# A change to a kernel

A Trainium2 kernel in Tile. Each change is traced through the code before it is run; then its result is given, and at the end why.

## The inputs

From the reference program:

~~~python
D_MODEL = 2048
BATCH = 1
SEQ = 1024
DEPTH = 1
D_MIX = D_MODEL
RET_HEAD_DIM = 128
RET_HEADS = (D_MIX // 2) // RET_HEAD_DIM
RET_WIDTH = RET_HEADS * RET_HEAD_DIM
RET_CHUNK = 128
RET_THETA = 10000.0
RET_DECAY_BASE = 5
GN_EPS = 1e-5
ATT_HEAD_DIM = 128
ATT_HEADS = (D_MIX - RET_WIDTH) // ATT_HEAD_DIM
ATT_KV_HEADS = 2
ATT_WIDTH = ATT_HEADS * ATT_HEAD_DIM
ATT_KV_WIDTH = ATT_KV_HEADS * ATT_HEAD_DIM
WINDOW = 128
ATT_BLOCK = 128
ROPE_THETA = 500000.0
ROPE_DIMS = ATT_HEAD_DIM // 4
NORM_EPS = 1e-6
MASK_VALUE = -1e30
D_IN_PROJ = 4 * RET_WIDTH + 2 * ATT_WIDTH + 2 * ATT_KV_WIDTH
kernel_name = "hybrid_retention_window_gqa_block"
_drawn_inputs = setup_inputs
def setup_inputs(seed: int = 0) -> dict:
    key = jax.random.key(seed)
    ks = jax.random.split(key, 10)
    x = jax.random.normal(ks[0], (BATCH, SEQ, D_MODEL), jnp.float32)
    w_in = jax.random.normal(ks[1], (DEPTH, D_MODEL, D_IN_PROJ), jnp.float32) * (D_MODEL ** -0.5)
    w_out = jax.random.normal(ks[2], (DEPTH, D_MIX, D_MODEL), jnp.float32) * (D_MIX ** -0.5)
    norm_w = 1.0 + 0.01 * jax.random.normal(ks[3], (DEPTH, D_MODEL), jnp.float32)
    exps = RET_DECAY_BASE + jnp.arange(RET_HEADS, dtype=jnp.float32)
    base_logit = jnp.log(2.0 ** exps - 1.0)
    decay_fwd = base_logit[None] + 0.01 * jax.random.normal(ks[4], (DEPTH, RET_HEADS), jnp.float32)
    decay_bwd = base_logit[None] + 0.01 * jax.random.normal(ks[5], (DEPTH, RET_HEADS), jnp.float32)
    gn_w = 1.0 + 0.01 * jax.random.normal(ks[6], (DEPTH, RET_WIDTH), jnp.float32)
    gn_b = 0.01 * jax.random.normal(ks[7], (DEPTH, RET_WIDTH), jnp.float32)
    sink = jax.random.normal(ks[8], (DEPTH, ATT_HEADS), jnp.float32)
    final_norm_w = 1.0 + 0.01 * jax.random.normal(ks[9], (D_MODEL,), jnp.float32)
    return {"x": x, "w_in": w_in, "w_out": w_out, "norm_w": norm_w,
            "decay_fwd": decay_fwd, "decay_bwd": decay_bwd, "gn_w": gn_w, "gn_b": gn_b,
            "sink": sink, "final_norm_w": final_norm_w}
def setup_inputs(seed=0):
    import zlib
    import numpy as np
    out = dict(_drawn_inputs(seed))
    spreads = {}
    factors = {'norm_w': 7.269, 'gn_w': 8.0, 'gn_b': 8.0, 'sink': 8.0, 'final_norm_w': 5.569}
    for name, (base, spread) in spreads.items():
        noise = np.random.default_rng([zlib.crc32(name.encode()), seed]).standard_normal(out[name].shape)
        drawn = base * np.exp(spread * noise) if base else spread * noise
        out[name] = __import__('jax').numpy.asarray(drawn.astype(out[name].dtype))
    for name, factor in factors.items():
        out[name] = (out[name] * factor).astype(out[name].dtype)
    return out
~~~

## The kernel

This version passes the check below. Parts that the changes do not touch are left out, as marked.

~~~python
from collections import deque
from contextlib import ExitStack
from functools import partial
import concourse.bass as bass
import concourse.tile as tile
from concourse import mybir
from concourse.masks import make_identity
from concourse._compat import with_exitstack
F32 = mybir.dt.float32
F32R = mybir.dt.float32r
BF16 = mybir.dt.bfloat16
AF = mybir.ActivationFunctionType
# ... lines 13 to 15 left out
DRAM = bass.MemoryType.DRAM
P = 128
S = 1024
D = 2048
KT = D // P
NT = S // P
HALF = 512
RH = 8
AH = 8
KVH = 2
GN_EPS = 1e-5
NORM_EPS = 1e-6
SCALE = float(P) ** -0.5
# ... lines 29 to 45 stand in the diff
    ctx: ExitStack,
    tc: tile.TileContext,
    x, w_in, w_out, norm_w, decay_fwd, decay_bwd, gn_w, gn_b, sink, final_norm_w,
    rot_r, rot_a, dist_f, dist_b, steps, band,
    out,
):
    nc = tc.nc
    x, w_in, w_out, out = x[0], w_in[0], w_out[0], out[0]
    const = ctx.enter_context(tc.tile_pool(name="const", bufs=1))
    dram = ctx.enter_context(tc.tile_pool(name="dram", bufs=1, space=DRAM))
    psp = ctx.enter_context(tc.tile_pool(name="psp", bufs=4, space=PSUM))
    def right(name):
        return tc.tile_pool(name=name, bufs=1, reuse_waits="tile", side="right")
    def pj():
        return psp.tile([P, HALF], F32, name="pj", tag="pj", bufs=4)
    def ax():
        return psp.tile([P, HALF], F32, name="ax", tag="ax", bufs=4)
    def low(dst, src, high):
        nc.vector.tensor_tensor(out=dst, in0=src, in1=high.bitcast(F32), op=ALU.subtract)
    def split(dst_h, dst_l, src):
        nc.scalar.copy(out=dst_h, in_=src)
        low(dst_l, src, dst_h)
    def add(dst, a, b):
        nc.vector.tensor_tensor(out=dst, in0=a, in1=b, op=ALU.add)
    def sub(dst, a, b):
        nc.vector.tensor_tensor(out=dst, in0=a, in1=b, op=ALU.subtract)
    def mm3(po, aH, aL, bH, bL, first=True, last=True, **kw):
        nc.tensor.matmul(po, aH, bH, start=first, stop=False, **kw)
        nc.tensor.matmul(po, aH, bL, start=False, stop=False, **kw)
        nc.tensor.matmul(po, aL, bH, start=False, stop=last, **kw)
    def blk(i, n=1):
        return slice(i * P, (i + n) * P)
    def half(i):
        return slice(i * HALF, (i + 1) * HALF)
    def chunks(t):
        return t.rearrange("p (c e) -> p c e", e=P)
    ctx.enter_context(tc.manual_schedule(engines={mybir.EngineType.PE}))
    jobs = []
    def start(job):
        if next(job, True) is None:
            jobs.append(job)
    def tick():
        jobs[:] = [j for j in jobs if next(j, True) is None]
    def idle(n):
        for _ in range(n):
            yield
    def together(*parts):
        parts = list(parts)
        while parts:
            parts = [p for p in parts if next(p, True) is None]
            yield
# ... lines 97 to 112 stand in the diff
    def ct():
        return wp.tile([P, HALF], F32, name="ct", tag="ct", bufs=8)
    def operand(src):
# ... lines 116 to 142 stand in the diff
        put(1, b11)
        yield
        put(2, b21)
        yield
        t1, t2 = tmp(), tmp()
        sub(t1, b12, b11)
        sub(t2, b22, t1)
        put(6, t2)
        yield
        put(5, t1)
        yield
        sub(b12, b22, b12)
        put(7, b12)
        yield
        put(3, b22)
        yield
        sub(t2, b21, t2)
        put(4, t2)
# ... lines 161 to 174 stand in the diff
            if i == 4:
                store(1, 0, t)
            else:
                held[i, a] = t
        else:
# ... lines 180 to 192 stand in the diff
                held = {}
                for i in PRODUCTS:
                    prepare()
# ... lines 196 to 201 stand in the diff
                                k == 0 and i in (1, 2, 5), k == M - 1, skip_group_check=True)
# ... lines 203 to 222 stand in the diff
        t = combp.tile([P, 2, D], F32, name="xt", tag=f"c{i}")
# ... lines 224 to 325 stand in the diff
            for t in range(4):
                nc.tensor.transpose(pt[:, blk(t)], src[:, blk(b * 4 + t)], ident)
# ... lines 328 to 333 stand in the diff
        while clock[0] < max(since[b] for b in blocks) + 8:
            yield
    def attention():
        with right("att") as att:
            bnd = att.tile([P, 3 * P], F32, name="bnd")
            nc.sync.dma_start(out=bnd, in_=band)
            snk = att.tile([P, AH], F32, name="snk")
            nc.sync.dma_start(out=snk, in_=sink.to_broadcast([P, AH]))
# ... lines 342 to 356 left out
            def heads(i):
# ... lines 358 to 361 left out
                st = {}
                def window(n):
                    return max(n - 1, 0), min(n + 2, NT)
                def queries(n):
                    st["q", n] = qH, qL = [att.tile([P, 2, P], F32R, name="qb" + c, bufs=2) for c in "HL"]
                    split(qH, qL, q[:, :, blk(n)])
                def scores(n):
# ... lines 369 to 372 left out
                    for h in range(2):
                        sp = ax()
                        mm3(sp[:, 0:w], qH[:, h], qL[:, h], kH[:, lo * P:hi * P], kL[:, lo * P:hi * P])
                        st["s", n, h] = s = att.tile([P, 3 * P + 1], F32, name="s", bufs=4)
# ... lines 377 to 386 left out
                def turn(n):
                    lo, hi = window(n)
                    st["p", n] = pH, pL = [att.tile([P, 3, 2, P], F32R, name="p" + c) for c in "HL"]
                    for h in range(2):
                        s, pt = st.pop(("s", n, h)), ax()
                        for j in range(hi - lo):
                            nc.tensor.transpose(pt[:, blk(j)], s[:, blk(j)], ident)
                        split(pH[:, 0:hi - lo, h], pL[:, 0:hi - lo, h], chunks(pt[:, 0:(hi - lo) * P]))
                def values(n):
# ... lines 396 to 399 left out
                    po = st["po"].rearrange("p (n h e) -> p n h e", n=2, h=2)
# ... lines 401 to 410 left out
                for n in range(NT + 2):
# ... lines 412 to 416 left out
                    if 1 <= n <= NT:
                        turn(n - 1)
                    yield
                    if n + 1 < NT:
                        queries(n + 1)
                    yield
            yield from needs("akv")
            yield from rotate_att(att, (T_AK, T_AK + 1))
            yield from needs("aq0")
# ... lines 426 to 434 stand in the diff
            yield from heads(6)
        yield from retention()
    def retention():
        with right("ret") as ret:
            H2 = 2 * RH
            small = {n: ret.tile([P, H2], F32, name=n) for n in ("dec", "lg", "au", "az", "aq", "qd", "kd", "cd")}
# ... lines 441 to 457 left out
            for n in (17, 15, 13, 11, 9, 7, 5, 3, 1):
                nc.vector.tensor_tensor(out=lg, in0=lg, in1=aq, op=ALU.mult)
                nc.vector.tensor_scalar(out=lg, in0=lg, scalar1=1.0 / n, scalar2=None, op0=ALU.add)
            nc.vector.tensor_tensor(out=lg, in0=lg, in1=az, op=ALU.mult)
            nc.vector.tensor_scalar(out=dec, in0=dec, scalar1=0.0, scalar2=None, op0=ALU.min)
            nc.vector.scalar_tensor_tensor(out=lg, in0=lg, scalar=-2.0, in1=dec, op0=ALU.mult, op1=ALU.add)
            nc.scalar.activation(out=qd[:, 0:RH], in_=lg[:, 0:RH], func=AF.Exp, scale=stp[:, 0:1])
            nc.scalar.activation(out=qd[:, RH:H2], in_=lg[:, RH:H2], func=AF.Exp, scale=stp[:, 1:2])
            nc.scalar.activation(out=kd[:, 0:RH], in_=lg[:, 0:RH], func=AF.Exp, scale=stp[:, 2:3])
# ... lines 467 to 478 stand in the diff
                nc.vector.tensor_scalar(out=dT, in0=dT, scalar1=SCALE, scalar2=None, op0=ALU.mult)
                yield from idle(4)
                v = ret.tile([P, NT, P], F32, name="v_tok")
# ... lines 482 to 487 stand in the diff
                    yield
# ... lines 489 to 495 stand in the diff
                    kvp = ax()
                    todo = []
                    for i in range(i0, min(i0 + 2, NT - 1)):
                        for d in range(2):
                            c, to = (NT - 1 - i, NT - 2 - i) if d else (i, i + 1)
# ... lines 501 to 506 stand in the diff
                        if i == 0:
                            nc.vector.tensor_copy(out=cur[:, d], in_=p)
                        else:
                            nc.vector.scalar_tensor_tensor(out=cur[:, d], in0=prev[:, d], scalar=cd[:, d * RH + h:d * RH + h + 1],
                                                           in1=p, op0=ALU.mult, op1=ALU.add)
# ... lines 512 to 533 stand in the diff
                        yy = y[:, c0 + a0:c0 + a1]
                        nc.vector.scalar_tensor_tensor(
# ... lines 536 to 685 stand in the diff
            c = half(g)
            nc.vector.tensor_tensor(out=r[:, c], in0=po, in1=r[:, c], op=ALU.add)
            junk = op.tile([P, HALF], BF16, name="junk", bufs=1)
            nc.scalar.activation(out=junk, in_=r[:, c], func=AF.Square, accum_out=ssq[:, t, g:g + 1])
            if g == LG - 1:
                part[t] = op.tile([P, 1], F32, name="part", bufs=8)
                nc.vector.tensor_reduce(out=part[t], in_=ssq[:, t, 0:LG], axis=AX.X, op=ALU.add)
# ... lines 693 to 695 left out
        def finish(r, t):
            rows = blk(t)
            rs = op.tile([P, 1], F32, name="rs", bufs=2)
            nc.vector.tensor_scalar(out=rs, in0=ssq[:, t, LG:GROUPS], scalar1=part[t], scalar2=1.0 / D, op0=ALU.add, op1=ALU.mult)
            nc.gpsimd.tensor_tensor(out=rs, in0=rs, in1=neg_half[:, 0:1], op=ALU.pow)
            q = [half(g) for g in range(GROUPS)]
            nc.vector.tensor_scalar(out=r[:, q[0]], in0=r[:, q[0]], scalar1=rs, scalar2=None, op0=ALU.mult)
            nc.vector.scalar_tensor_tensor(out=r[:, q[3]], in0=r[:, q[3]], scalar=rs, in1=fw[:, q[3]], op0=ALU.mult, op1=ALU.mult)
            for c in q[1:3]:
                nc.scalar.mul(r[:, c], r[:, c], rs)
            for c in q if t == NT - 1 else (slice(0, D),):
# ... lines 707 to 713 stand in the diff
            def early(g, kk):
                if late and kk % 3 == 1:
# ... lines 716 to 725 stand in the diff
                else:
                    load_r(0)
                for t in range(4):
                    residual(po[t], rt[t], 4 * hf + t, g)
                    if g == LG:
                        late.append(partial(finish, rt[t], 4 * hf + t))
        load_r(LG)
# ... lines 733 to 739 stand in the diff
    import numpy as np
    f32 = np.float32
    def angles(half, theta):
        inv = (np.float64(theta) ** (-np.arange(half) / half)).astype(f32)
        a = (inv[:, None] * np.arange(S, dtype=f32)[None, :]).astype(np.float64)
        return np.cos(a).astype(f32), np.sin(a).astype(f32)
    def rotation(half, theta):
# ... lines 747 to 762 left out
def kernel(**inputs):
# ... lines 764 to 772 left out
    for name, v in given.items():
        a = _np.ascontiguousarray(v)
        arrays[f"in_{name}_dram"] = a
        args.append(nc.dram_tensor(f"in_{name}_dram", a.shape, _mybir.dt.from_np(a.dtype), kind="ExternalInput").ap())
    for i, (shape, dtype) in enumerate(_OUTS):
        dt = _mybir.dt.from_np(_np.dtype(dtype))
        args.append(nc.dram_tensor(f"out_{i}_dram", shape, dt, kind="ExternalOutput").ap())
# ... lines 780 to 783 left out
~~~

## The check

Each version is built for the chip and then run in the instruction-level simulator with its race detector on. The run must end, and the outputs must be finite and agree with the reference within bounds. A version can fail by a data race, a semaphore race, a deadlock, NaN or inf, wrong values, a read of memory that it has not written, or a refusal by the build. The simulator fills memory that was never written with NaN and refuses most reads of bytes that still belong to an earlier tile. Tile gives a tile its slot at its first write; tiles of one tag take their slots in the order in which the code first writes them, while other ready work may be reordered; a deadlock over slots is found when the kernel is built.

## Change 1, to the kernel above

~~~diff
--- before.py
+++ after.py
@@ -29,17 +29,14 @@
 M = 4
 PRODUCTS = (1, 2, 6, 5, 7, 3, 4)
 ON_X = (1, 6, 7, 4)
-LAST_PART = KT // 2
 BLOCKS = {
     "akv": 5120, "aq0": 4096, "aq1": 4608, "ag0": 5632, "ag1": 6144,
     "rk0": 1024, "rk1": 1536, "rq0": 0, "rq1": 512, "rv0": 2048, "rv1": 2560, "rg0": 3072, "rg1": 3584,
 }
 T_RQ, T_RK, T_RV, T_RG, T_AQ, T_AK, T_AV, T_AG = 0, 8, 16, 24, 32, 40, 42, 44
-PHASES = (
-    (0, ("akv", "aq0", "aq1", "rk0", "rq0", "rv0")),
-    (1, ("akv", "aq0", "aq1", "rk0", "rq0", "rv0", "rk1", "rq1", "rv1", "ag0", "ag1", "rg0", "rg1")),
-    (0, ("rk1", "rq1", "rv1", "ag0", "ag1", "rg0", "rg1")),
-)
+QKV = ("akv", "aq0", "aq1", "rk0", "rq0", "rv0", "rk1", "rq1", "rv1")
+GATES = ("ag0", "ag1", "rg0", "rg1")
+PHASES = ((0, QKV), (1, QKV + GATES), (0, GATES))
 AHEAD = 2
 @with_exitstack
 def hybrid_layer_kernel(
@@ -97,16 +94,15 @@
     pr = [dram.tile([P, S], F32, name=f"pr{i}") for i in range(52)]
     mix = [dram.tile([P, S], F32, name=f"mix{i}") for i in range(KT)]
     kept = [{i: dram.tile([P, 2, M, HALF], F32R, name=f"kept{k}_{i}") for i in PRODUCTS} for k in range(2)]
-    h_scr = [dram.tile([P, M, S], F32, name=f"h_scr{s}") for s in range(2)]
     ident = const.tile([P, P], F32, name="ident")
     make_identity(nc, ident)
-    vec_t = const.tile([P, 2 * RH], F32, name="vec_t")
-    gw, gb = vec_t[:, 0:RH], vec_t[:, RH:]
+    vec_t = const.tile([P, KT + 2 * RH], F32, name="vec_t")
+    nw, gw, gb = vec_t[:, 0:KT], vec_t[:, KT:KT + RH], vec_t[:, KT + RH:]
+    rms = const.tile([P, NT], F32, name="rms")
     neg_half = const.tile([P, NT], F32, name="neg_half")
     nc.vector.memset(neg_half, -0.5)
-    strassen = ExitStack()
-    combp = strassen.enter_context(tc.tile_pool(name="comb", bufs=1))
-    wp = strassen.enter_context(tc.tile_pool(name="wp", bufs=1))
+    combp = ctx.enter_context(tc.tile_pool(name="comb", bufs=1))
+    wp = ctx.enter_context(tc.tile_pool(name="wp", bufs=1))
     w_v = w_in.rearrange("(k p) c -> p k c", p=P)
     def comb_tile(i):
         return combp.tile([P, 2, M, HALF], F32R, name=f"c{i}", tag=f"c{i}")
@@ -116,27 +112,41 @@
         wH, wL = (wp.tile([P, M, 2 * P], F32R, name=n, tag=n, bufs=AHEAD) for n in ("wH", "wL"))
         split(wH, wL, src)
         return wH, wL
+    def quarter(part, b, n, k):
+        t = wp.tile([P, M, 2 * P], F32, name=f"a{n}{k}", tag=f"a{n}{k}")
+        k0, c0 = (2 * part + k - 1) * M, BLOCKS[b] + 2 * P * (n - 1)
+        nc.sync.dma_start(out=t, in_=w_v[:, k0:k0 + M, c0:c0 + 2 * P])
+        return t
+    QUARTERS = ((1, 1), (1, 2), (2, 1), (2, 2))
+    units = [(part, b) for part, blocks in PHASES for b in blocks]
+    w_next = {}
     def operands():
-        for part, blocks in PHASES:
-            for b in blocks:
-                r = []
-                for s in range(2):
-                    r.append(wp.tile([P, M, HALF], F32, name=f"r{s}", tag=f"r{s}"))
-                    k0 = (2 * part + s) * M
-                    nc.sync.dma_start(out=r[s], in_=w_v[:, k0:k0 + M, BLOCKS[b]:BLOCKS[b] + HALF])
-                (a11, a21), (a12, a22) = ((t[:, :, 0:2 * P], t[:, :, 2 * P:]) for t in r)
-                yield operand(a11)
-                yield operand(a12)
-                s2 = wp.tile([P, M, 2 * P], F32, name="s2", tag="s2")
-                sub(a11, a11, a21)
-                sub(s2, a22, a11)
-                yield operand(s2)
-                add(a21, a21, a22)
-                yield operand(a21)
-                yield operand(a11)
-                sub(a12, a12, s2)
-                yield operand(a12)
-                yield operand(a22)
+        for u in range(len(units)):
+            a = dict(w_next)
+            def then(n, k):
+                if u + 1 < len(units):
+                    w_next[n, k] = quarter(*units[u + 1], n, k)
+            a11, a12, a21, a22 = (a[q] for q in QUARTERS)
+            yield operand(a11)
+            yield operand(a12)
+            s2 = wp.tile([P, M, 2 * P], F32, name="s2", tag="s2")
+            sub(a11, a11, a21)
+            sub(s2, a22, a11)
+            yield operand(s2)
+            add(a21, a21, a22)
+            op = operand(a21)
+            then(2, 1)
+            yield op
+            op = operand(a11)
+            then(1, 1)
+            yield op
+            sub(a12, a12, s2)
+            op = operand(a12)
+            then(1, 2)
+            yield op
+            op = operand(a22)
+            then(2, 2)
+            yield op
     def combine(b11, b12, b21, b22, tmp, sink):
         def put(i, src):
             split(*sink(i), src)
@@ -161,14 +171,17 @@
         yield
     done, seen = set(), set()
     comb = {}
-    def evict(b, i, a, bank, held):
-        first = b not in seen
-        def store(n, m, t):
-            dst = pr[BLOCKS[b] // P + 2 * n + a][:, half(m)]
+    stores = []
+    def flush():
+        for first, dst, t in stores:
             if first:
                 nc.sync.dma_start(out=dst, in_=t)
             else:
                 nc.gpsimd.dma_start(out=dst, in_=t, accum_op=ALU.add)
+        stores.clear()
+    def evict(b, i, a, bank, held):
+        def store(n, m, t):
+            stores.append((b not in seen, pr[BLOCKS[b] // P + 2 * n + a][:, half(m)], t))
         if i in (1, 6, 5, 4):
             t = ct()
             nc.scalar.copy(out=t, in_=bank)
@@ -180,13 +193,11 @@
             t = held.pop(({2: 1, 7: 5, 3: 6}[i], a))
             add(t, bank, t)
             store(*{2: (0, 0), 7: (1, 1), 3: (0, 1)}[i], t)
-    def project(on_done):
-        ops, ready = operands(), deque()
-        def prepare():
-            if (op := next(ops, None)) is not None:
-                ready.append(op)
-        for _ in range(AHEAD - 1):
-            prepare()
+    ops, ready = operands(), deque()
+    def prepare():
+        if (op := next(ops, None)) is not None:
+            ready.append(op)
+    def project(on_done, on_free):
         for p, (part, blocks) in enumerate(PHASES):
             for b in blocks:
                 X, Y = [pj(), pj()], [pj(), pj()]
@@ -196,6 +207,8 @@
                     wH, wL = ready.popleft()
                     bank, c = (X if i in ON_X else Y), comb[i]
                     for k in range(M):
+                        if k == M - 1:
+                            flush()
                         for a in range(2):
                             w = blk(a)
                             mm3(bank[a], wH[:, k, w], wL[:, k, w], c[:, 0, k], c[:, 1, k],
@@ -203,20 +216,18 @@
                             if k == M - 1:
                                 evict(b, i, a, bank[a], held)
                         advance()
-                    if b == blocks[-1] and p + 1 < len(PHASES):
-                        comb[i] = comb_tile(i)
-                        for hl in range(2):
-                            nc.gpsimd.dma_start(out=comb[i][:, hl], in_=kept[PHASES[p + 1][0]][i][:, hl])
+                    if b == blocks[-1]:
+                        on_free(p, i)
                 if b in seen:
                     done.add(b)
                 seen.add(b)
                 on_done(p, b)
+        flush()
+    PART = D // 2
     stp_ = ExitStack()
     st = stp_.enter_context(right("st"))
-    for i in PRODUCTS:
-        if i in (1, 2, 6):
-            comb[i] = comb_tile(i)
-    nwb = st.tile([P, D], F32, name="nwb", tag="nwb")
+    for i in (1, 2, 6):
+        comb[i] = comb_tile(i)
     src0 = st.tile([P, 2, M, S], F32, name="src0")
     xt = []
     for i in (5, 7, 3, 4):
@@ -224,102 +235,105 @@
         xt += [t[:, 0], t[:, 1]]
     def load_x(t):
         for c in range(2):
-            c = slice(c * S, (c + 1) * S)
+            c = slice(c * PART, (c + 1) * PART)
             nc.sync.dma_start(out=xt[t][:, c], in_=x[blk(t), c])
     def norm_x(t):
         ss = st.tile([P, 2], F32, name="ss", bufs=4)
         for i in range(2):
-            c = slice(i * S, (i + 1) * S)
+            c = slice(i * PART, (i + 1) * PART)
             junk = wp.tile([P, S], BF16, name="junk", tag="ct", bufs=8)
             if i:
                 nc.vector.tensor_tensor_reduce(out=junk, in0=xt[t][:, c], in1=xt[t][:, c], scale=1.0, scalar=0.0,
                                                op0=ALU.mult, op1=ALU.add, accum_out=ss[:, i:i + 1])
             else:
                 nc.scalar.activation(out=junk, in_=xt[t][:, c], func=AF.Square, accum_out=ss[:, i:i + 1])
-        rs = st.tile([P, 1], F32, name="rs", bufs=4)
+        rs = rms[:, t:t + 1]
         add(rs, ss[:, 0:1], ss[:, 1:2])
         nc.vector.tensor_scalar(out=rs, in0=rs, scalar1=1.0 / D, scalar2=NORM_EPS, op0=ALU.mult, op1=ALU.add)
         nc.gpsimd.tensor_tensor(out=rs, in0=rs, in1=neg_half[:, 0:1], op=ALU.pow)
-        for i in range(2):
-            c = slice(i * S, (i + 1) * S)
-            nc.vector.scalar_tensor_tensor(out=xt[t][:, c], in0=xt[t][:, c], scalar=rs, in1=nwb[:, c],
-                                           op0=ALU.mult, op1=ALU.mult)
-    def turn_x(t, q):
+        nc.vector.tensor_scalar(out=xt[t][:, 0:PART], in0=xt[t][:, 0:PART], scalar1=rs, scalar2=None, op0=ALU.mult)
+    def turn(dst, parts, k):
         pt = ax()
-        for i in range(4):
-            nc.tensor.transpose(pt[:, blk(i)], xt[t][:, blk(4 * q + i)], ident)
-        if q < 2:
-            nc.scalar.copy(out=src0[:, q, :, blk(t)], in_=chunks(pt))
-        else:
-            sg = st.tile([P, M, P], F32, name="sg", bufs=3)
-            nc.scalar.copy(out=sg, in_=chunks(pt))
-            nc.sync.dma_start(out=h_scr[q - 2][:, :, blk(t)], in_=sg)
-    parts = []
-    def rest_of_x():
-        for t in (6, 7):
-            for q in range(4):
-                turn_x(t, q)
-                yield
-        for i in (5, 7, 3, 4):
-            comb[i] = comb_tile(i)
-        for _ in range(5):
-            for p in parts:
-                next(p)
-        stp_.close()
-        start(second_part())
-        for i in PRODUCTS:
-            for hl in range(2):
-                yield from idle(3)
-                nc.sync.dma_start(out=kept[0][i][:, hl].bitcast(F32), in_=comb[i][:, hl].bitcast(F32))
+        for i, part in enumerate(parts):
+            nc.tensor.transpose(pt[:, blk(i)], part, ident)
+        nc.scalar.activation(out=dst, in_=pt, func=AF.Copy, scale=nw[:, k:k + 1])
+    def turn_x(m, k):
+        turn(src0[:, k // M, k % M, half(m)], [xt[4 * m + i][:, blk(k)] for i in range(4)], k)
     def second_part():
+        x2 = x[:, PART:].rearrange("s (h c) -> s h c", h=2)
         with right("k2") as k2:
             for j in range(2):
                 src = k2.tile([P, 2, 2, S], F32, name="src")
-                for s in range(2):
-                    nc.sync.dma_start(out=src[:, s], in_=h_scr[s][:, 2 * j:2 * j + 2])
+                for m in range(2):
+                    xp = []
+                    for t in range(4 * m, 4 * m + 4):
+                        xp.append(k2.tile([P, 2, 2 * P], F32, name="xp", bufs=4))
+                        nc.sync.dma_start(out=xp[-1], in_=x2[blk(t), :, 2 * P * j:2 * P * (j + 1)])
+                        yield
+                    yield from idle(3)
+                    for i in range(4):
+                        nc.vector.tensor_scalar(out=xp[i], in0=xp[i], scalar1=rms[:, 4 * m + i:4 * m + i + 1], scalar2=None, op0=ALU.mult)
+                    yield from idle(3)
+                    for s in range(2):
+                        for i in range(2):
+                            turn(src[:, s, i, half(m)], [xp[t][:, s, blk(i)] for t in range(4)], (2 + s) * M + 2 * j + i)
+                            yield
                 out_of = {}
                 def sink(i):
                     out_of[i] = [k2.tile([P, 2, HALF], F32R, name="sk" + c, bufs=2) for c in "HL"]
                     return out_of[i]
-                yield from idle(6)
+                yield from idle(2)
                 for _ in combine(*(src[:, s, :, half(m)] for s in range(2) for m in range(2)),
                                  lambda: k2.tile([P, 2, HALF], F32, name="tt", bufs=2), sink):
+                    yield from idle(3)
                     for i in list(out_of):
                         for n, t in enumerate(out_of.pop(i)):
                             nc.sync.dma_start(out=kept[1][i][:, n, 2 * j:2 * j + 2].bitcast(F32), in_=t.bitcast(F32))
-                    yield from idle(4)
-    nc.sync.dma_start(out=nwb, in_=norm_w.to_broadcast([P, D]))
+        for i in PRODUCTS:
+            for hl in range(2):
+                yield from idle(5)
+                nc.sync.dma_start(out=kept[0][i][:, hl].bitcast(F32), in_=comb[i][:, hl].bitcast(F32))
+    vec = st.tile([KT + 2 * RH, P], F32, name="vec")
+    for r0, n, src in ((0, KT, norm_w), (KT, RH, gn_w), (KT + RH, RH, gn_b)):
+        nc.sync.dma_start(out=vec[r0:r0 + n, :], in_=src[0].rearrange("(k p) -> k p", p=P))
     for t in range(4):
         load_x(t)
-    vec = st.tile([2 * RH, P], F32, name="vec")
-    for r0, src in ((0, gn_w), (RH, gn_b)):
-        nc.sync.dma_start(out=vec[r0:r0 + RH, :], in_=src[0].rearrange("(k p) -> k p", p=P))
+        if t in (1, 2):
+            w_next[1, t] = quarter(*units[0], 1, t)
+    for t in range(4, NT):
+        load_x(t)
+        if t in (5, 6):
+            w_next[2, t - 4] = quarter(*units[0], 2, t - 4)
     pv = ax()
-    nc.tensor.transpose(pv[:, 0:2 * RH], vec, ident[0:2 * RH, 0:2 * RH])
-    nc.scalar.copy(out=vec_t, in_=pv[:, 0:2 * RH])
-    def rotate(pool, table, rows, partners):
+    nc.tensor.transpose(pv[:, 0:KT + 2 * RH], vec, ident[0:KT + 2 * RH, 0:KT + 2 * RH])
+    nc.scalar.copy(out=vec_t, in_=pv[:, 0:KT + 2 * RH])
+    def rotate(pool, table, sets):
         for m in range(2):
-            xr, xs, cs = (pool.tile([P, HALF], F32, name=n, tag=n) for n in ("rx", "rs", "rt"))
-            for t, of in ((xr, rows), (xs, partners)):
-                n = of[0][2]
-                for i, (c, r, _) in enumerate(of):
-                    nc.sync.dma_start(out=t[i * n:(i + 1) * n], in_=pr[c][r:r + n, half(m)])
-            np_ = rows[0][2] * len(rows)
-            for k, t in ((0, xr), (1, xs)):
-                if k:
-                    cs = pool.tile([P, HALF], F32, name="rt", tag="rt")
-                nc.sync.dma_start(out=cs, in_=table[:, k, half(m)])
-                nc.vector.tensor_tensor(out=t[0:np_], in0=t[0:np_], in1=cs[0:np_], op=ALU.mult)
+            cs = [pool.tile([P, HALF], F32, name=f"rt{k}") for k in range(2)]
+            for k in range(2):
+                nc.sync.dma_start(out=cs[k], in_=table[:, k, half(m)])
+            for of in sets:
+                ts = [pool.tile([P, HALF], F32, name=f"rx{k}") for k in range(2)]
+                for t, runs in zip(ts, of):
+                    n = runs[0][2]
+                    for i, (c, r, _) in enumerate(runs):
+                        nc.sync.dma_start(out=t[i * n:(i + 1) * n], in_=pr[c][r:r + n, half(m)])
+                    yield
+                yield from idle(5)
+                n = of[0][0][2]
+                u = slice(0, n * len(of[0]))
+                for t, f in zip(ts, cs):
+                    nc.vector.tensor_tensor(out=t[u], in0=t[u], in1=f[u], op=ALU.mult)
+                    yield
+                add(ts[0][u], ts[0][u], ts[1][u])
+                yield from idle(2)
+                for i, (c, r, _) in enumerate(of[0]):
+                    nc.sync.dma_start(out=pr[c][r:r + n, half(m)], in_=ts[0][i * n:(i + 1) * n])
                 yield
-            add(xr[0:np_], xr[0:np_], xs[0:np_])
-            n = rows[0][2]
-            for i, (c, r, _) in enumerate(rows):
-                nc.sync.dma_start(out=pr[c][r:r + n, half(m)], in_=xr[i * n:(i + 1) * n])
-            yield
-    def rotate_att(pool, tiles):
-        return rotate(pool, rot_a, [(c, 0, 32) for c in tiles], [(c, r, 16) for c in tiles for r in (16, 0)])
-    def rotate_ret(pool, c):
-        return rotate(pool, rot_r, [(c, 0, P)], [(c, 64, 64), (c, 0, 64)])
+    def rotate_att(pool, *sets):
+        return rotate(pool, rot_a, [([(c, 0, 32) for c in tiles], [(c, r, 16) for c in tiles for r in (16, 0)]) for tiles in sets])
+    def rotate_ret(pool, h):
+        return rotate(pool, rot_r, [([(c, 0, P)], [(c, 64, 64), (c, 0, 64)]) for c in (T_RK + h, T_RQ + h)])
     def transposed(src):
         for b in range(2):
             pt = ax()
@@ -328,6 +342,7 @@
             yield b, pt
     clock = [0]
     since = {}
+    finished = set()
     def needs(*blocks):
         while not all(b in done for b in blocks):
             yield
@@ -426,9 +441,8 @@
             yield from rotate_att(att, range(T_AQ, T_AQ + 4))
             yield from idle(4)
             yield from load_kv(0)
-            yield from heads(0)
             yield from needs("aq1")
-            yield from rotate_att(att, range(T_AQ + 4, T_AQ + 8))
+            yield from together(heads(0), rotate_att(att, range(T_AQ + 4, T_AQ + 8)))
             yield from heads(2)
             yield from load_kv(1)
             yield from heads(4)
@@ -467,12 +481,16 @@
             nc.scalar.activation(out=kd[:, RH:H2], in_=lg[:, RH:H2], func=AF.Exp, scale=stp[:, 3:4])
             nc.scalar.activation(out=cd, in_=lg, func=AF.Exp, scale=stp[:, 4:5])
             nc.vector.tensor_scalar(out=kd, in0=kd, scalar1=SCALE, scalar2=None, op0=ALU.mult)
+            loaded, busy = {}, set()
+            def load(h):
+                loaded[h] = []
+                for c, name, tag in ((T_RV, "vT", "vdq"), (T_RK, "kT", "kT"), (T_RQ, "qT", "qT")):
+                    t = ret.tile([P, S], F32, name=name, tag=tag)
+                    nc.sync.dma_start(out=t, in_=pr[c + h])
+                    loaded[h].append(t)
             def head(h):
-                kT, qT = (ret.tile([P, S], F32, name=n) for n in ("kT", "qT"))
-                vT = ret.tile([P, S], F32, name="vT", tag="vdq")
-                for t, c in ((vT, T_RV), (kT, T_RK), (qT, T_RQ)):
-                    nc.sync.dma_start(out=t, in_=pr[c + h])
-                dT = ret.tile([P, P], F32, name="dT", bufs=2)
+                vT, kT, qT = loaded.pop(h)
+                dT = ret.tile([P, P], F32, name="dT")
                 nc.vector.tensor_scalar(out=dT, in0=df, scalar1=lg[:, h:h + 1], scalar2=None, op0=ALU.mult)
                 nc.vector.scalar_tensor_tensor(out=dT, in0=db, scalar=lg[:, RH + h:RH + h + 1], in1=dT, op0=ALU.mult, op1=ALU.add)
                 nc.scalar.activation(out=dT, in_=dT, func=AF.Exp)
@@ -482,6 +500,19 @@
                 for b, pt in transposed(vT):
                     nc.scalar.copy(out=v[:, 4 * b:4 * b + 4], in_=chunks(pt))
                     yield
+                sds = []
+                for b in range(2):
+                    sc = ax()
+                    for t in range(4):
+                        c = blk(4 * b + t)
+                        nc.tensor.matmul(sc[:, blk(t)], kT[:, c], qT[:, c], start=True, stop=True)
+                    sd = ret.tile([P, 4, P], F32, name="sd", tag="sd", bufs=2)
+                    nc.vector.tensor_tensor(out=sd, in0=chunks(sc),
+                                            in1=dT.rearrange("p (o e) -> p o e", o=1).broadcast_to([P, 4, P]), op=ALU.mult)
+                    sds.append(sd)
+                    yield
+                while busy:
+                    yield
                 k_tok = ret.tile([P, NT, P], F32, name="k_tok", tag="y")
                 for b, pt in transposed(kT):
                     nc.scalar.copy(out=k_tok[:, 4 * b:4 * b + 4], in_=chunks(pt))
@@ -489,7 +520,7 @@
                 vd = ret.tile([P, NT, 2, P], F32, name="vd", tag="vdq")
                 for d in range(2):
                     nc.scalar.mul(vd[:, :, d], v, kd[:, d * RH + h:d * RH + h + 1])
-                yield
+                yield from idle(3)
                 sH, sL = (ret.tile([P, NT, 2, P], F32R, name="s" + c) for c in "HL")
                 prev = None
                 for i0 in range(0, NT - 1, 2):
@@ -501,6 +532,7 @@
                             p = kvp[:, blk(len(todo))]
                             nc.tensor.matmul(p, k_tok[:, c], vd[:, c, d], start=True, stop=True)
                             todo.append((i, d, to, p))
+                    yield
                     for i, d, to, p in todo:
                         if d == 0:
                             cur = ret.tile([P, 2, P], F32, name="st", bufs=2)
@@ -512,22 +544,20 @@
                         split(sH[:, to, d], sL[:, to, d], cur[:, d])
                         if d == 1:
                             prev = cur
-                    yield
-                    yield
+                            yield
                 qhl = ret.tile([P, 2, S], F32R, name="qhl", tag="vdq")
                 qH, qL = qhl[:, 0], qhl[:, 1]
                 split(qH, qL, qT)
                 y = ret.tile([P, NT, P], F32, name="y", tag="y")
                 bn = ret.tile([P, NT, 6], F32, name="bn")
                 mv = ret.tile([P, NT, 2], F32, name="mv")
+                yield from idle(3)
                 def cross(c0):
                     cr = ax().rearrange("p (c d e) -> p c d e", d=2, e=P)
                     for t in range(2):
                         c = c0 + t
                         lo, hi = (1 if c == 0 else 0), (1 if c == NT - 1 else 2)
                         mm3(cr[:, t, lo:hi], qH[:, blk(c)], qL[:, blk(c)], sH[:, c, lo:hi], sL[:, c, lo:hi])
-                    return cr
-                def add_cross(c0, cr):
                     for d in range(2):
                         a0 = 1 if (c0 == 0 and d == 0) else 0
                         a1 = 1 if (c0 == NT - 2 and d == 1) else 2
@@ -536,150 +566,192 @@
                             out=yy, in0=cr[:, a0:a1, d], scalar=qd[:, d * RH + h:d * RH + h + 1], in1=yy,
                             op0=ALU.mult, op1=ALU.add)
                 for b in range(2):
-                    sc = ax()
-                    for t in range(4):
-                        c = blk(4 * b + t)
-                        nc.tensor.matmul(sc[:, blk(t)], kT[:, c], qT[:, c], start=True, stop=True)
-                    sd = ret.tile([P, 4, P], F32, name="sd", tag="sd", bufs=2)
-                    nc.vector.tensor_tensor(out=sd, in0=chunks(sc),
-                                            in1=dT.rearrange("p (o e) -> p o e", o=1).broadcast_to([P, 4, P]), op=ALU.mult)
-                    yield from idle(2)
-                    cr0 = cross(4 * b)
-                    yield
                     yi = ax()
                     for t in range(4):
-                        nc.tensor.matmul(yi[:, blk(t)], sd[:, t], v[:, 4 * b + t], start=True, stop=True)
+                        nc.tensor.matmul(yi[:, blk(t)], sds[b][:, t], v[:, 4 * b + t], start=True, stop=True)
                     nc.scalar.copy(out=y[:, 4 * b:4 * b + 4], in_=chunks(yi))
-                    add_cross(4 * b, cr0)
-                    yield
-                    add_cross(4 * b + 2, cross(4 * b + 2))
-                    for c in range(4 * b, 4 * b + 4):
-                        nc.vector.bn_stats(out=bn[:, c], in_=y[:, c])
-                        nc.vector.bn_aggr(out=mv[:, c], in_=bn[:, c])
-                    yield
+                    yield
+                    for c0 in (4 * b, 4 * b + 2):
+                        cross(c0)
+                        yield
+                if h + 1 < RH:
+                    yield from needs(*(n + str((h + 1) // 4) for n in ("rk", "rq", "rv")))
+                    while h + 1 not in rotated:
+                        yield
+                    load(h + 1)
+                busy.add(h)
+                start(normed(h, y, bn, mv))
+            def normed(h, y, bn, mv):
+                for c in range(NT):
+                    nc.vector.bn_stats(out=bn[:, c], in_=y[:, c])
+                    nc.vector.bn_aggr(out=mv[:, c], in_=bn[:, c])
+                    if c % 4 == 3:
+                        yield
                 rs = ret.tile([P, NT], F32, name="rstd")
                 nc.vector.tensor_scalar(out=rs, in0=mv[:, :, 1], scalar1=GN_EPS, scalar2=None, op0=ALU.add)
                 nc.gpsimd.tensor_tensor(out=rs, in0=rs, in1=neg_half, op=ALU.pow)
+                yield from idle(2)
                 for c in range(NT):
                     nc.vector.tensor_scalar(out=y[:, c], in0=y[:, c], scalar1=mv[:, c, 0:1], scalar2=rs[:, c:c + 1],
                                             op0=ALU.subtract, op1=ALU.mult)
-                yield from idle(4)
+                    if c % 4 == 3:
+                        yield
+                yield from idle(3)
+                outs = []
                 for b, pt in transposed(y.rearrange("p c e -> p (c e)")):
-                    yo = ret.tile([P, HALF], F32, name="yo", tag="sd", bufs=2)
+                    yo = ct()
                     nc.scalar.activation(out=yo, in_=pt, func=AF.Identity, scale=gw[:, h:h + 1], bias=gb[:, h:h + 1])
-                    nc.sync.dma_start(out=mix[h][:, half(b)], in_=yo)
-                    yield
-            yield from needs("rk0", "rq0")
-            yield from rotate_ret(ret, T_RK)
-            yield from rotate_ret(ret, T_RQ)
-            for h in range(RH):
-                yield from needs(*(n + str(h // 4) for n in ("rk", "rq", "rv")))
-                more = []
-                if h + 1 < RH:
-                    n = h + 1
-                    def rotations(n=n):
-                        yield from needs("rk" + str(n // 4), "rq" + str(n // 4))
-                        yield from rotate_ret(ret, T_RK + n)
-                        yield from rotate_ret(ret, T_RQ + n)
-                    more = [rotations()]
-                yield from together(head(h), *more)
+                    outs.append((mix[h][:, half(b)], yo))
+                    yield
+                busy.discard(h)
+                yield
+                for dst, yo in outs:
+                    nc.sync.dma_start(out=dst, in_=yo)
+                finished.add(h)
+            rotated = set()
+            def rotations():
+                for h in range(RH):
+                    yield from needs("rk" + str(h // 4), "rq" + str(h // 4))
+                    yield from rotate_ret(ret, h)
+                    yield from idle(3)
+                    rotated.add(h)
+            turning = rotations()
+            def heads():
+                while 0 not in rotated:
+                    yield
+                yield from needs("rv0")
+                load(0)
+                for h in range(RH):
+                    yield from head(h)
+                while len(finished) < RH:
+                    yield
+            yield from together(heads(), turning)
     def advance():
         clock[0] += 1
         tick()
+    parts = [combine(*(src0[:, s, 2 * j:2 * j + 2, half(m)] for s in range(2) for m in range(2)),
+                     lambda: st.tile([P, 2, HALF], F32, name="tt", bufs=4),
+                     lambda i, j=j: tuple(comb[i][:, hl, 2 * j:2 * j + 2] for hl in range(2))) for j in range(2)]
+    started = []
+    def rest_of_x():
+        yield
+        for t in (6, 7):
+            norm_x(t)
+            yield
+        yield
+        for j in range(2):
+            for s in range(2):
+                for k in range(2):
+                    turn_x(1, s * M + 2 * j + k)
+                if s:
+                    next(parts[j])
+                yield
+        for n in range(4):
+            i = (5, 7, 3, 4)[n]
+            comb[i] = comb_tile(i)
+            for p in parts:
+                next(p)
+                yield
+            if n < 3:
+                yield from idle(2)
+        for p in parts:
+            next(p, None)
+        stp_.close()
+        yield
+        yield from second_part()
+        started.append(True)
     for t in range(4):
         norm_x(t)
-        for q in range(4):
-            turn_x(t, q)
-    late = []
-    def in_nwb():
-        if not late:
-            t = st.tile([P, 2, 2, HALF], F32, name="late", tag="nwb")
-            late.extend((t[:, 0], t[:, 1]))
-        return late.pop()
-    tmps = (lambda: st.tile([P, 2, HALF], F32, name="tt", bufs=2), in_nwb)
-    parts += [combine(*(src0[:, s, 2 * j:2 * j + 2, half(m)] for s in range(2) for m in range(2)),
-                      tmps[j], lambda i, j=j: tuple(comb[i][:, hl, 2 * j:2 * j + 2] for hl in range(2))) for j in range(2)]
-    for _ in range(2):
-        for p in parts:
-            next(p)
-    for t in range(4, 8):
-        load_x(t)
-        norm_x(t)
-        if t < 6:
-            for q in range(4):
-                turn_x(t, q)
+    prepare()
+    for s in range(2):
+        for j in range(2):
+            for k in range(2):
+                turn_x(0, s * M + 2 * j + k)
+            next(parts[j])
+        norm_x(4 + s)
     start(rest_of_x())
+    def on_free(p, i):
+        if p + 1 < len(PHASES):
+            assert started
+            comb[i] = comb_tile(i)
+            for hl in range(2):
+                nc.gpsimd.dma_start(out=comb[i][:, hl], in_=kept[PHASES[p + 1][0]][i][:, hl])
+        else:
+            free_for_y(i)
     def on_done(p, b):
         if b in done:
             since.setdefault(b, clock[0])
         if p == 1 and b == "akv":
             start(attention())
-    project(on_done)
-    strassen.close()
     GROUPS = D // HALF
+    LG = GROUPS - 1
     order = list(range(RH, KT)) + list(range(RH))
-    hpool = ctx.enter_context(tc.tile_pool(name="hpool", bufs=1, reuse_waits="tile"))
-    wop = ctx.enter_context(tc.tile_pool(name="wop", bufs=1, reuse_waits="tile"))
-    fw = wop.tile([P, D], F32, name="fw")
     yt = [{}, {}]
-    def load_part(src, dst):
-        raw = wop.tile([P, HALF], F32, name="w_raw", tag="w_raw", bufs=3)
-        nc.sync.dma_start(out=raw, in_=src)
+    y_free = [[], []]
+    def free_for_y(i):
+        hf = 0 if i in (1, 2, 6, 5) else 1
+        y_free[hf] += [combp.tile([P, 2, M, HALF], F32R, name="y", tag=f"c{i}")[:, :, q] for q in range(M)]
+        if i == 7:
+            start(load_ys(0, RH))
+    def load_ys(hf, n):
+        for _ in range(n):
+            load_y(hf, len(yt[hf]))
+            yield
+    def load_y(hf, kk):
+        t = order[kk]
+        raw = wp.tile([P, 2, HALF], F32, name="yr", tag=("a21", "s2")[kk % 2])
+        o, g = raw[:, 0], raw[:, 1]
+        nc.sync.dma_start(out=o, in_=mix[t][:, half(hf)])
+        nc.sync.dma_start(out=g, in_=pr[T_RG + t if t < RH else T_AG + t - RH][:, half(hf)])
+        nc.scalar.activation(out=g, in_=g, func=AF.Silu)
+        nc.vector.tensor_tensor(out=o, in0=o, in1=g, op=ALU.mult)
+        d = y_free[hf].pop(0)
+        yt[hf][kk] = d[:, 0], d[:, 1]
+        split(d[:, 0], d[:, 1], o)
+    wo_v = w_out.rearrange("(k p) c -> p k c", p=P)
+    def rows(kk, g, dst=None):
+        raw = wp.tile([P, 2, HALF], F32, name="wo", tag=f"a1{1 + len(traced) % 2}")
+        traced.append(raw)
+        nc.sync.dma_start(out=raw, in_=wo_v[:, order[kk]:order[kk] + 2, half(g)])
+        if dst is None:
+            dst = [wp.tile([P, 2, HALF], F32R, name=n, tag=n, bufs=AHEAD) for n in ("wH", "wL")]
         split(*dst, raw)
         return dst
-    def load_rows(src):
-        return load_part(src, [wop.tile([P, HALF], F32R, name=n, tag=n, bufs=4) for n in ("wH", "wL")])
-    def wide(po, left, load, also=lambda kk: None):
-        ws = {}
-        for kk in range(KT):
-            ws[kk] = load(kk)
-            todo = {0: [(0, 0), (0, 1)], 1: [(1, 0), (1, 1), (0, 2), (0, 3), (1, 2), (1, 3)]}.get(kk, [(kk, t) for t in range(4)])
-            for k, t in todo:
-                mm3(po[t], *left(k, t), *ws[k], k == 0, k == KT - 1)
-            advance()
-            also(kk)
-    y4 = {}
-    def slot(dtype, shape, c, kk):
-        if kk % 4 == 0:
-            y4[c] = hpool.tile([P, 4] + shape, dtype, name="slot", tag=f"h{c}{kk // 4}")
-        return y4[c][:, kk % 4]
-    def load_y(hf, kk):
-        t = order[kk]
-        while t < RH and jobs:
-            advance()
-        if hf:
-            raw = [wop.tile([P, HALF], F32, name="y_raw", tag="y_raw", bufs=4) for _ in range(2)]
-        else:
-            raw = slot(F32, [2, HALF], "L", kk)
-            raw = [raw[:, 0], raw[:, 1]]
-        nc.sync.dma_start(out=raw[0], in_=mix[t][:, half(hf)])
-        nc.sync.dma_start(out=raw[1], in_=pr[T_RG + t if t < RH else T_AG + t - RH][:, half(hf)])
-        nc.scalar.activation(out=raw[1], in_=raw[1], func=AF.Silu)
-        nc.vector.tensor_tensor(out=raw[0], in0=raw[0], in1=raw[1], op=ALU.mult)
-        t = slot(F32R, [2, HALF], "HL"[hf], kk)
-        yt[hf][kk] = t[:, 0], t[:, 1]
-        split(t[:, 0], t[:, 1], raw[0])
-    def load_wo(kk, g, resident=False):
-        src = w_out[blk(order[kk]), half(g)]
-        if not resident:
-            return load_rows(src)
-        t = slot(F32R, [2, HALF], "H", kk)
-        return load_part(src, (t[:, 0], t[:, 1]))
-    def left(hf):
-        return lambda kk, t: [a[:, blk(t)] for a in yt[hf][kk]]
+    traced = []
+    groups = [(hf, g) for hf in range(2) for g in range(GROUPS - hf)]
+    def wide_operands():
+        yield from ops_in
+        for hf, g in groups:
+            for kk in range(0, KT, 2):
+                yield rows(kk, g)
+    ops_in = ops
+    ops = wide_operands()
+    project(on_done, on_free)
     def group(hf, g, also=lambda kk: None):
-        def load(kk):
-            if hf == 0 and g == 0:
-                load_y(0, kk)
-            return load_wo(kk, g)
         po = [(pj if g % 2 == 0 else ax)() for t in range(4)]
-        wide(po, left(hf), load, also)
+        for kk in range(0, KT, 2):
+            while hf == g == 0 and kk + 1 not in yt[0]:
+                if len(yt[0]) >= RH and jobs and (len(yt[0]) - RH) not in finished:
+                    advance()
+                else:
+                    load_y(0, len(yt[0]))
+            prepare()
+            wH, wL = ready.popleft()
+            for k, t in ((k, t) for ts in ((0, 1), (2, 3)) for k in range(2) for t in ts):
+                yH, yL = yt[hf][kk + k]
+                mm3(po[t], yH[:, blk(t)], yL[:, blk(t)], wH[:, k], wL[:, k], kk + k == 0, kk + k == KT - 1)
+            for k in range(2):
+                advance()
+                also(kk + k)
         return po
     po = group(0, 0)
     assert not jobs
-    nc.sync.dma_start(out=fw, in_=final_norm_w.rearrange("(o d) -> o d", o=1).to_broadcast([P, D]))
     with right("op") as op:
-        LG = GROUPS - 1
+        fw = op.tile([P, D], F32, name="fw")
+        nc.sync.dma_start(out=fw, in_=final_norm_w.rearrange("(o d) -> o d", o=1).to_broadcast([P, D]))
+        spare = [wp.tile([P, 2, HALF], F32R, name="y", tag=n) for n in ("a22",)]
+        spare += [op.tile([P, 2, HALF], F32R, name="y", tag=f"y{i}") for i in range(3)]
+        y_free[1] += spare
         part = {}
         ssq = op.tile([P, NT, GROUPS], F32, name="ssq")
         def residual(po, r, t, g):
@@ -707,7 +779,7 @@
                 nc.sync.dma_start(out=out[rows, c], in_=r[:, c])
         ws, late = {}, []
         for hf in range(2):
-            rt = [op.tile([P, D], F32, name="r", bufs=6) for t in range(4)]
+            rt = [op.tile([P, D], F32, name="r", bufs=4) for t in range(4)]
             def load_r(g):
                 for t in range(4):
                     nc.sync.dma_start(out=rt[t][:, half(g)], in_=x[blk(4 * hf + t), half(g)])
@@ -716,10 +788,16 @@
                     late.pop(0)()
                 if hf == 0 and kk % 3 == 0 and len(yt[1]) < KT:
                     load_y(1, len(yt[1]))
-                if hf == 1 and g and kk % 2 == 1:
-                    ws[len(ws)] = load_wo(len(ws), LG, True)
-                if kk == KT // 2:
+                if hf == 1 and g and kk % 4 == 3:
+                    k = len(ws)
+                    if k % M == 0:
+                        last.append(combp.tile([P, 2, M, HALF], F32R, name="wo", tag=f"c{(1, 2, 6, 5)[k // M]}"))
+                    for n in range(2):
+                        ws[k + n] = last[-1][:, 0, k % M + n], last[-1][:, 1, k % M + n]
+                    rows(k, LG, [last[-1][:, hl, k % M:k % M + 2] for hl in range(2)])
+                if kk == (KT // 2 if hf == 0 or g else KT - 4):
                     load_r(g)
+            last = []
             for g in range(GROUPS - hf):
                 if hf or g:
                     po = group(hf, g, lambda kk: early(g, kk))
@@ -733,7 +811,7 @@
         for t in range(4):
             po = ax()
             for kk in range(KT):
-                mm3(po, *left(1)(kk, t), *ws[kk], kk == 0, kk == KT - 1)
+                mm3(po, *(a[:, blk(t)] for a in yt[1][kk]), *ws[kk], kk == 0, kk == KT - 1)
             residual(po, rt[t], 4 + t, LG)
             finish(rt[t], 4 + t)
 def _tables():
~~~

### Trace

1. Hunks in order.
- Constants: `PHASES` is now QKV on part 0, QKV+GATES on part 1, GATES on part 0.
- Allocations: `h_scr` goes. `vec_t` becomes [128,32] with `nw` in it, and `rms` is [128,8]. `comb` and `wp` live to the end.
- `operands` reads four `quarter` tiles (tags a11..a22, bufs 1), prefetched by `then`.
- `evict` defers its stores to `flush`. `project` gets `on_free`.
- x: `norm_x` scales only the first half, `turn` applies `nw`, and `second_part` rereads x.
- `rotate` becomes tags rt0/rt1/rx0/rx1 with sets. `heads(0)` runs together with a rotation.
- Retention: `load`, `busy`, `normed`, `finished`, `rotated`; yo moves to tag ct.
- Tail: y in the c* tags and `spare`, w_out rows in pairs, r bufs 4, `fw` in op.

2. Quarters. `c0 = BLOCKS[b] + 2 * P * (n - 1)` and `k0 = (2 * part + k - 1) * M` give a21 = second columns of the first rows, as the old r[0][:, :, 2P:] was. `then(2, 1)` comes after `operand(a21)`, the last reader. a11, a12 and a22 follow the same pattern. Before unit 0 the keys (1,1),(1,2),(2,1),(2,2) are filled at t=1,2,5,6. `dict(w_next)` for unit u+1 runs after `then(2, 2)`. One operand is ahead and one in use: AHEAD=2 slots suffice.

3. Norm. x is scaled by rs per token and by nw per feature, k = D tile. First half: `turn_x(m, k)`, k = s*M+2j+i. Second half: column 1024+512s+256j+128i is k=8+4s+2j+i, which equals `(2 + s) * M + 2 * j + i`. `rms` columns 0..7 are all written by `norm_x` by tick 2, before `second_part`. `pv` transposes vec [32,128] and is copied before the first `turn`. The scale operand is [128,1] fp32 in SBUF, which the Trainium skill's ScalarE page allows.

4. Is comb[i] ready when product i is traced? The first `next` of `rest_of_x` stops at its yield. Ticks 1-2 norm 6 and 7, tick 3 is empty, ticks 4-7 turn m=1 with put(6) at 5 and 7. Then put(5) at 8,9, put(7) at 12,13, put(3) at 16,17, put(4) at 20,21. The products begin after 8 (i=6), 12, 16, 20 and 24 ticks. Products 1 and 2 were put beforehand: m=0, s=0, then s=1, matching b11 and b21. Each is in time. xt[0..3] have their last read before comb_tile(5); xt[4..7] by tick 7.

5. Does `assert started` hold? The count is 22 ticks to the close, then 2 x (28+2+21)=102, then 14 x 5=70: about 195. The first `on_free(0, 1)` comes after 8*28+4=228 ticks. kept[0] is therefore saved from the phase 0 contents before the reload.

6. Deferred stores: could a job read pr before its store is traced? `done` is set at the end of product 4, while the flush comes at k=3 of the next product, three ticks on. `needs` holds until `max(since...) + 8`. Closed. The last block's stores are flushed at the end of `project`, and rg is read by `load_y` only for kk>=8. The ag blocks were flushed long before `load_ys`. ct slots: held 6 and 5 make four, pending at most two, yo two: at most eight, and none waits on a tile traced eight later.

7. `load_ys(0, RH)` starts after product 7 of the last block: one load at once, then eight ticks in products 3 and 4. Seven loads and its end fit exactly, so it cannot run on into kk=8 unguarded. Tags: a21 was last read for product 5; s2 by `sub(a12, a12, s2)`, traced at the start of product 7. `rows` takes a11 at product 4, after `operand(a11)`. a22 for `spare` is free after the last operand. y_free[0] has 4 x 4=16 and y_free[1] has 12+4=16. Mix 8..15 needs attention finished: it begins about 36 ticks into phase 1 and has some 430 ticks; part of its yields are in lines left out, but the printed loops total roughly half that.

8. Group (0,0): at kk=14 it advances until head 7 is in `finished`, at tick T. `normed` ends at T, later in the list than the retention job. At T+1 `heads` ends and `together` yields; at T+2 the job ends. The two `advance()` calls of that iteration are exactly these, so `assert not jobs` holds. A job appended during `tick` is still visited by the live list and kept.

9. Retention tags. `load(h + 1)` follows the last traced reads of kT, qT and qhl. k_tok (tag y) waits for `while busy`, and `busy.discard(h)` follows the transposes of y. sd's two slots hold both `sds`, read before the next head writes. kvp is held over at most two yields, with ample ax slots. Loads wait on `rotated`, and rotation writes are traced before. Rotating aq1 tiles beside heads(0) touches pr tiles 36..39, not heads 0 and 1.

10. Tail. r bufs 4: for hf=1 the first `load_r(0)` is at kk=12, and the four `finish` calls go at kk=1,4,7,10. Closed by `KT - 4`. ws: kk%4==3 gives 4 calls in each of g=1,2, two rows each, 16. Tags c1,c2,c6,c5 then hold yt[0], whose reads are over. Row pairs are contiguous in `order`. In hf=0, 18 openings cover the 16 `load_y(1, ..)` calls. Start flags: each po starts once, at kk+k==0, alone in its bank.

11. Space. Left side now: comb 114688 + wp (16384+4096+16384+16384=53248) + const 704 = 168640. ret: kT,qT 8192, vdq 8192, v and y 8192, s 16384, sd 4096, st 2048, dT 512, df/db 1024, rotate 8192, small about 832: 57664, total 226304. The passing code had hpool 131072, wop 38912 and const 608 with ret 56128 open during its group(0,0): 226720. So the new peak is below one already accepted. op: fw 8192, y 12288, r 32768, rest about 1500: 223400. att grows by 2048 and cannot be summed from the printed lines; that is the remaining doubt.

12. Weighing. No step leaves a failing access. The riskiest new one is the deferred store of the last product against readers of pr, closed by `flush()` at k == M-1 together with the eight-tick delay in `needs`. The next is `assert not jobs`, closed by the two advances after head 7. The forecast is that the version passes, with the att pool's space as the leading alternative.

Verdict before the run: it passes the check (chance of passing: 85 in 100).

### Result

The version deadlocked.

~~~text
DeadlockException: Deadlock detected!
Tile kT_10257 (needed by I-10258, InstDMACopy from kernel.py::489) is waiting for a slot of tag 'kT' (without tag= or offset=, a tile's tag is its name) of pool 'ret' (bufs=1); all of that tag's slots are held by kT_9666.
Tile qT_10259 (needed by I-10260, InstDMACopy from kernel.py::489) is waiting for a slot of tag 'qT' (without tag= or offset=, a tile's tag is its name) of pool 'ret' (bufs=1); all of that tag's slots are held by qT_9668.
Tile yr_9778 (needed by I-9779, InstDMACopy from kernel.py::704) is waiting for a slot of tag 's2' of pool 'wp' (bufs=1); all of that tag's slots are held by yr_9735.
Tile y_9521 (needed by I-9740, InstTensorCopy from kernel.py::63) is waiting for a slot of tag 'c1' of pool 'comb' (bufs=1); all of that tag's slots are held by y_9520.
Tile yr_9803 (needed by I-9804, InstDMACopy from kernel.py::704) is waiting for a slot of tag 'a21' of pool 'wp' (bufs=1); all of that tag's slots are held by yr_9759.
Tile qhl_10181 (needed by I-10182, InstTensorCopy from kernel.py::63) is waiting for a slot of tag 'vdq' of pool 'ret' (bufs=1); all of that tag's slots are held by vd_9985.
Tile dT_10570 (needed by I-10571, InstTensorScalarPtr from kernel.py::494) is waiting for a slot of tag 'dT' (without tag= or offset=, a tile's tag is its name) of pool 'ret' (bufs=1); all of that tag's slots are held by dT_10269.
Tile wo_10025 (needed by I-10026, InstDMACopy from kernel.py::715) is waiting for a slot of tag 'a11' of pool 'wp' (bufs=1); all of that tag's slots are held by wo_9955.
Tile wH_9957 (needed by I-9959, InstTensorCopy from kernel.py::63) is waiting for a slot of tag 'wH' (without tag= or offset=, a tile's tag is its name) of pool 'wp' (bufs=2); all of that tag's slots are held by wH_9816, wH_9907.
Tile wo_10084 (needed by I-10085, InstDMACopy from kernel.py::715) is waiting for a slot of tag 'a12' of pool 'wp' (bufs=1); all of that tag's slots are held by wo_9988.
[cut]
~~~

## Trying a fix

The message says that `y_9521` waits for tag `c1` of pool `comb` (bufs=1), held by `y_9520`. The added comprehension in `free_for_y` calls `combp.tile` once per `q`, so four full tiles of one tag are made and each contributes one quarter. `y_9520` keeps `yt[0][0]`, which the matmuls read in every `group(0, g)`. `y_9521` is for kk=1, whose matmuls stand in `group(0, 0)`; PE keeps its order, so those later reads never come. The `yr` lines for `s2` and `a21` and the `wH`, `wo` and `ret` lines fit the same stall; the message is cut after them. A repair can call `combp.tile` once per tag and slice that tile four times. The same statement serves `c7`, `c3` and `c4` for `y_free[1]`, so they are mended too.

~~~diff
--- before.py
+++ after.py
@@ -691,5 +691,6 @@
     def free_for_y(i):
         hf = 0 if i in (1, 2, 6, 5) else 1
-        y_free[hf] += [combp.tile([P, 2, M, HALF], F32R, name="y", tag=f"c{i}")[:, :, q] for q in range(M)]
+        y = combp.tile([P, 2, M, HALF], F32R, name="y", tag=f"c{i}")
+        y_free[hf] += [y[:, :, q] for q in range(M)]
         if i == 7:
             start(load_ys(0, RH))
~~~

All four quarters now belong to one tile, so kk=1 needs no release by kk=0. Tags c1, c2, c6 and c5 give the 16 operands of half 0; c7, c3 and c4 give 12, and `spare` gives 4. Tile sizes are unchanged, so no space is added. The later `wo` tiles on c1, c2, c6 and c5 follow all reads of `yt[0]`. What remains is a second fault hidden by the deadlock, in slots, space or values; a pass is likely. Chance of passing: 84 in 100.

The patched version passed the check.

The run confirms that one tile per tag, cut into four views, lets the build finish and the outputs agree with the reference; the patched version was not run on a chip. The patch cures the fault for the check, adds no order and gives up no part of the change. Of the tags of pool `comb`, the printed part of the message names only `c1`; the tags `c7`, `c3` and `c4` were mended by the same statement, and no run tested them alone.

## Why change 1 failed

The rule that decides the case is that tiles of one tag share its `bufs` slots, here one, and each `tile()` call makes a new tile, whatever part of it is then sliced off. A slot passes on only after the last use of the tile that holds it, so operands that must be live together under a tag with one slot have to be views of one tile.

Before the change, the removed `slot` kept to this: it called `hpool.tile` only at `if kk % 4 == 0:` and returned `y4[c][:, kk % 4]` for each of the four operands.

On a chip. The build stops while the instructions are being ordered, so no program exists and nothing reaches a chip.

The trace in hindsight. Step 7 went wrong. It wrote "y_free[0] has 4 x 4=16" and counted list entries as if they were places in memory. It never quoted the comprehension or asked how many times `combp.tile` runs. Sixteen entries stood on sixteen tiles over four one-slot tags. `group` shows that each `yt[0]` entry is read again for each g, so four tiles of one tag had to be live together. Both facts are printed.

Step 1 passed over the same place as "y in the c* tags". Step 12 ranked the deferred stores and then `assert not jobs` as the riskiest points, with the space of the att pool as the leading alternative, and left the slots of the c* tags out. Step 10's "c1,c2,c6,c5 then hold yt[0], whose reads are over" took each tag to hold four operands at once, which holds only in the patched version. Step 11's doubt about the space of att had no bearing on the failure, and the patched version, with tiles of the same sizes, passed.

To carry over. Where a change builds a list of slices from a pool, check whether `tile()` is evaluated once or once per element, and compare the number of tiles live together under each tag with its `bufs`.
